# A change to a kernel

A Trainium2 kernel in raw Bass. Each change is traced through the code before it is run; then its result is given, and at the end why.

## The inputs

From the reference program:

~~~python
D_MODEL = 4096
BATCH = 1
SEQ = 256
DEPTH = 1
MLA_HEADS = 16
Q_LORA_RANK = 1024
KV_LORA_RANK = 512
QK_NOPE_DIM = 128
QK_ROPE_DIM = 64
QK_HEAD_DIM = QK_NOPE_DIM + QK_ROPE_DIM
V_HEAD_DIM = 128
MLA_WIDTH = MLA_HEADS * V_HEAD_DIM
ROPE_THETA = 10000.0
Q_BLOCK = 128
DIL_GROUPS = ((128, 1), (512, 4), (2048, 16))
N_DIL_GROUPS = 3
DSWA_HEADS_PER_GROUP = 8
DSWA_HEADS = N_DIL_GROUPS * DSWA_HEADS_PER_GROUP
DSWA_HEAD_DIM = 128
DSWA_QKV_WIDTH = DSWA_HEADS * DSWA_HEAD_DIM
DSWA_WIDTH = DSWA_HEADS_PER_GROUP * DSWA_HEAD_DIM
REL_BUCKETS = 32
REL_MAX_DISTANCE = 1024
DEEPNORM_ALPHA = (2.0 * DEPTH) ** 0.25
DEEPNORM_BETA = (8.0 * DEPTH) ** -0.25
LN_EPS = 1e-5
RMS_EPS = 1e-6
NEG_INF = -1e30
IN_SPLITS = (
    Q_LORA_RANK,
    KV_LORA_RANK + QK_ROPE_DIM,
    DSWA_QKV_WIDTH,
    DSWA_QKV_WIDTH,
    DSWA_QKV_WIDTH,
    MLA_WIDTH,
    DSWA_WIDTH,
    D_MODEL,
    D_MODEL,
)
IN_WIDTH = sum(IN_SPLITS)
DSWA_V_START = IN_OFFSETS[3]
~~~

The reference program's inputs, by name, type and shape:

~~~text
x: float32 [1, 256, 4096]
emb_ln_g: float32 [4096]
emb_ln_b: float32 [4096]
rel_bias: float32 [32, 24]
w_in: float32 [1, 4096, 22080]
q_a_norm_g: float32 [1, 1024]
w_q_b: float32 [1, 1024, 3072]
kv_a_norm_g: float32 [1, 512]
w_kv_b: float32 [1, 512, 4096]
w_o_mla: float32 [1, 2048, 4096]
w_o_dswa: float32 [1, 1024, 4096]
w_out: float32 [1, 4096, 4096]
ln_g: float32 [1, 4096]
ln_b: float32 [1, 4096]
~~~

## The kernel

This version passes the check below. Parts that the changes do not touch are left out, as marked.

~~~python
import numpy as np
from contextlib import ExitStack, contextmanager
import concourse.bass as bass
from concourse import mybir
F32 = mybir.dt.float32
F32R = mybir.dt.float32r
ALU = mybir.AluOpType
ACT = mybir.ActivationFunctionType
AX = mybir.AxisListType
P = 128
D = 4096
SEQ = 256
TT = SEQ // P
Q_RANK, KV_RANK = 1024, 512
# ... lines 15 to 27 left out
COL_DQ = COL_KVA + KV_RANK + ROPE
# ... lines 29 to 34 left out
RES, LEN = TT, P
NDR, NDL = 2 * RES - 1, 2 * LEN - 1
ROWLEN = NDR * NDL
PITCH = 768
CW = 512
RING = 4
XPARTS = D // CW
AHEAD = 3
Z_CUTS = (0, 2, 4, 8, 16, 24, 32)
WARM = 3
KT = D // P
QUAD = CW // HD
UNIT_Q = 2 * QHD
KV_PAIRS, OTHER_PAIRS, GATE_PAIRS = 6, 4, 7
PAIRS = KV_PAIRS + OTHER_PAIRS + GATE_PAIRS
QUADS = KT // 2
BLOCK_COLS = [COL_DK + CW * n for n in range(2 * KV_PAIRS)] + [COL_DQ + 4 * CW, COL_DQ + 5 * CW, COL_GD, COL_GD + CW] \
    + [COL_GM + CW, COL_GM + 2 * CW, COL_GM + 3 * CW, COL_RD + 7 * CW] \
    + [COL_RM + CW * n for n in range(8)] + [COL_RD + CW * n for n in range(1, 7)]
# ... lines 54 to 63 stand in the diff
    return (0, 2)[g] if g < 2 else (g - NQ + 1) % HIS
def hi_user_before(g):
    users = [n for n in range(max(0, g - 2 * HIS), g) if hi_buffer(n) == hi_buffer(g)]
    return users[-1] if users else None
def sevens_before(g):
    return sum(is_seven(n) for n in range(g))
def splits_before(g):
    return g + sevens_before(g)
def pair_loads(p):
    return [(0, 2, BLOCK_COLS[2 * p])] if BLOCK_COLS[2 * p + 1] == BLOCK_COLS[2 * p] + CW else \
        [(i, 1, BLOCK_COLS[2 * p + i]) for i in range(2)]
def quad_arrivals(g):
    return 16 * sum(len(pair_loads(n // QUADS)) for n in range(g % RAWS, g + 1, RAWS))
def first_sums(g):
    return 16 * sum(is_seven(n) for n in range(g % RAWS, g + 1, RAWS))
def gated_pieces(p):
    if p < KV_PAIRS + OTHER_PAIRS - 1:
        return ()
    return (1, 2) if p == KV_PAIRS + OTHER_PAIRS - 1 else (1, 2, 4)
# ... lines 83 to 93 left out
def bucket_table():
# ... lines 95 to 103 left out
    for g, (window, dil) in enumerate(GROUPS):
# ... lines 105 to 111 left out
class Section:
    def __init__(self, name, turns, chunks):
        self.name, self.turns, self.chunks = name, turns, chunks
        self.per_slot, self.per_chunk = sum(c.slots for c in chunks), len(chunks)
def sections():
# ... lines 117 to 121 left out
    half = (KV_RANK + ROPE) // 2
# ... lines 123 to 126 left out
    out = [
        Section("start", None,
                [full(COL_QA, 0, "hT")]
                + [Chunk("in", COL_KVA + half * n, 0, "h", KT // 2, 2, half, s) for n, s in ((0, "qa0"), (1, "kva0"))]
                + [full(COL_QA + CW, 0, "kva1")]),
# ... lines 132 to 144 left out
    for s in out:
        s.slot0, s.chunk0 = slot, chunk
        slot += s.per_slot * (s.turns or 1)
        chunk += s.per_chunk * (s.turns or 1)
        assert s.slot0 % RING == 0 and s.per_slot % RING == 0
        assert s.turns is None or s.per_chunk % 2 == 0
    return out, slot, chunk
SECTIONS, NSLOTS, NCHUNKS = sections()
SEC = {s.name: s for s in SECTIONS}
# ... lines 154 to 162 left out
def slots_of(section):
    n = 0
    for ci, c in enumerate(section.chunks):
        for j in range(c.slots):
            yield c, ci, j, n
            n += 1
class Steps:
    def __init__(self, engine, sem):
        self.engine, self.sem, self.n, self.i, self.per = engine, sem, 0, None, 0
    def enter(self, i, per):
        self.i, self.per, self.base = i, per, self.n
    def leave(self, turns_):
        if self.i is not None:
            assert self.n - self.base == self.per, (self.sem, self.n - self.base)
            self.n = self.base + self.per * turns_
            self.i = None
    def done(self, ins):
        ins.then_inc(self.sem, 1)
        self.n += 1
    def wait(self):
# ... lines 183 to 189 stand in the diff
ROWS = ROWS_LO + 3
def z_piece_of(k):
    return [n for n, end in enumerate(Z_CUTS[1:]) if k < end][0]
def bias_dmas(head):
    return TT if head < QUAD else 1
def bias_arrivals(head):
    return 16 * sum(bias_dmas(n) for n in range(head + 1) if n % 2 == head % 2)
def program(nc, x, emb_g, emb_b, rel_bias, w_in, qa_g, w_qb, kva_g, w_kvb, w_om, w_od, w_out, ln_g, ln_b, out):
    ident_c = nc.inline_tensor(np.eye(P, dtype=np.float32), name="identity_const").ap()
    rope_c = nc.inline_tensor(rope_table(), name="rope_const").ap()
    bucket_c = nc.inline_tensor(bucket_table(), name="bucket_const").ap()
    group_c = nc.inline_tensor(np.repeat(np.eye(NG, dtype=np.float32), GH, axis=1), name="group_const").ap()
# ... lines 202 to 207 stand in the diff
        base = (nc.sbuf_base + 31) // 32 * 32
# ... lines 209 to 218 stand in the diff
        oper_lo = sb("oper_lo", OPER + 32 * K, [P, KT, SEQ], F32R)
        w_raw = sb("w_raw", RINGS, [P, RING, 2 * CW])
        w_hi = sb("w_hi", RINGS + 16 * K, [P, RING, 2 * CW], F32R)
        w_lo = sb("w_lo", RINGS + 32 * K, [P, RING, 2 * CW], F32R)
        x_sb = sb("x_sb", R_A, [P, TT, D])
        am_hi = sb("am_hi", R_A, [P, MLA_HEADS, SEQ], F32R)
        am_lo = sb("am_lo", R_A + 16 * K, [P, MLA_HEADS, SEQ], F32R)
        resid = sb("resid", R_A, [P, TT, D])
        bucket_sb = sb("bucket_sb", R_B, [BUCKETS + NG, ROWLEN])
# ... lines 228 to 242 stand in the diff
        b_hi = sb("b_hi", R_B, [P, GH, SEQ], F32R)
        b_lo = sb("b_lo", R_B + 8 * K, [P, GH, SEQ], F32R)
        ln_g_row = sb("ln_g_row", R_B, [P, D])
        h_val = sb("h_val", R_C, [P, 4, SEQ])
        gm_sb = sb("gm_sb", R_C, [P, TT, MLA_W])
        gm_sig = sb("gm_sig", R_A, [P, 3, TT, CW])
        kva_hi = sb("kva_hi", R_C + 16 * K, [P, KV_RANK // P, SEQ], F32R)
        kva_lo = sb("kva_lo", R_C + 20 * K, [P, KV_RANK // P, SEQ], F32R)
        qa_sb = sb("qa_sb", R_C + 24 * K, [P, TT, Q_RANK])
        q_nope = sb("q_nope", R_C + 24 * K, [P, TT, 2, NOPE])
        q_rope = sb("q_rope", R_C + 26 * K, [P, TT, 2, ROPE])
        v_sb = sb("v_sb", R_C + 27 * K, [P, TT, 2, HD])
        qn_hi = sb("qn_hi", R_C + 29 * K, [P, 2, SEQ], F32R)
        a_sb = sb("a_sb", R_C, [P, TT, CW])
        dv_sb = sb("dv_sb", R_C + 4 * K, [P, TT, CW])
        dqT = sb("dqT", R_C + 8 * K, [P, QUAD, SEQ])
        dkT = sb("dkT", R_C + 12 * K, [P, QUAD, SEQ])
        o_sb = sb("o_sb", R_C + 16 * K, [P, NG, TT, QUAD, HD])
        gate_sb = sb("gate_sb", R_C + 28 * K, [P, TT, CW])
        dk_sb = sb("dk_sb", R_C + 28 * K, [P, TT, CW])
        ln_raw = sb("ln_raw", R_C, [ROWS, D])
        ln_rows_sb = sb("ln_rows_sb", R_C + 16 * K, [ROWS, D], F32R)
        o = SMALL
        ident = sb("ident", o, [P, P])
        rope_sb = sb("rope_sb", o + 512, [P, 2, TT, ROPE])
        kpeT = sb("kpeT", o + 1536, [P, SEQ], F32R)
        NV = 2 * KT + Q_RANK // P + KV_RANK // P
        gains = sb("gains", o + 2560, [P, NV])
        stat = sb("stat", o + 2880, [P, 16])
        pair = sb("pair", o + 3264, [P, TT, 2])
# ... lines 273 to 280 left out
        kva_sb = sb("kva_sb", TAIL + 1024, [P, TT, KV_RANK + ROPE])
# ... lines 282 to 293 left out
        qrope = sb("qrope", R_C + 31 * K, [P, TT, 2, ROPE])
# ... lines 295 to 298 left out
        stage = [sb(f"stage{n}", R_B + (4 + 8 * n) * K, [P, TT, CW]) for n in range(2)]
# ... lines 300 to 306 left out
        acc = [ctx.enter_context(nc.psum_tensor(f"acc{n}", [P, TT, CW], F32)) for n in range(2)]
        BK = [ctx.enter_context(nc.psum_tensor(f"bank{n}", [P, CW], F32)) for n in range(4)]
        bA, bB, bC, bD = BK
        def sem(name):
            return ctx.enter_context(nc.semaphore(name))
        w_loaded = [sem(f"w_loaded{n}") for n in range(RING)]
        w_hi_ready, w_lo_ready, slot_done, acc_free = (sem(n) for n in ("w_hi_ready", "w_lo_ready", "slot_done", "acc_free"))
        x_loaded = [sem(f"x_loaded{n}") for n in range(XPARTS)]
        consts_loaded, bias_in = sem("consts_loaded"), sem("bias_in")
        vector_step, pool_step, sqrt_ready, var_ready = (sem(n) for n in ("vector_step", "pool_step", "sqrt_ready", "var_ready"))
        gains_ps, gains_ready = sem("gains_ps"), sem("gains_ready")
        z_ready, hT_ps, hT_hi, hT_val, hT_lo = (sem(n) for n in ("z_ready", "hT_ps", "hT_hi", "hT_val", "hT_lo"))
        rows_ps, rows_ready, rows_ready2, rows_stored = (sem(n) for n in ("rows_ps", "rows_ready", "rows_ready2", "rows_stored"))
        sumsq_ready, normed, nT_ps, nT_hi, nT_val, nT_lo = (sem(n) for n in ("sumsq_ready", "normed", "nT_ps", "nT_hi", "nT_val", "nT_lo"))
        kpe_roped, kpe_ps, kpe_hi_ready, kpe_lo_ready = (sem(n) for n in ("kpe_roped", "kpe_ps", "kpe_hi_ready", "kpe_lo_ready"))
        gate_sig, gm_loaded, gm_gated = sem("gate_sig"), sem("gm_loaded"), sem("gm_gated")
        (q_evac, q_roped, qnT_ps, qpT_ps, knT_ps, qn_hi_ready, qp_hi_ready, kn_hi_ready, qk_lo_ready, scores, negmax, probs_ready,
         probsT_ps, probsT0, probsT1, o_ps, gated_ready, gT_ps, am_hi_ready, am_lo_ready) = (
            sem(n) for n in ("q_evac", "q_roped", "qnT_ps", "qpT_ps", "knT_ps", "qn_hi_ready", "qp_hi_ready", "kn_hi_ready",
                             "qk_lo_ready", "scores", "negmax", "probs_ready", "probsT_ps", "probsT0", "probsT1", "o_ps",
                             "gated_ready", "gT_ps", "am_hi_ready", "am_lo_ready"))
        (dT_ps, dTA_ready, dTB_ready, dscores, dnegmax, dprobs_ready, dprobsT_ps, dprobsT_ready, do_ps, do_ready,
         mdiff_ready, mexp_ready, mix_ready, bT_ps, b_hi_ready, b_lo_ready) = (
            sem(n) for n in ("dT_ps", "dTA_ready", "dTB_ready", "dscores", "dnegmax", "dprobs_ready", "dprobsT_ps",
                             "dprobsT_ready", "do_ps", "do_ready", "mdiff_ready", "mexp_ready", "mix_ready", "bT_ps",
                             "b_hi_ready", "b_lo_ready"))
        dk_loaded, dv_loaded, dq_loaded, gd_loaded, ym_stored = (
            sem(n) for n in ("dk_loaded", "dv_loaded", "dq_loaded", "gd_loaded", "ym_stored"))
        sig_m_loaded, ym_loaded = ([sem(f"{name}{n}") for n in range(2)] for name in ("sig_m_loaded", "ym_loaded"))
        bias_loaded = [sem(f"bias_loaded{n}") for n in range(2)]
        (r_sig, merged, mT_ps, m_hi, m_lo, h_done, ln_zeroed, ln_raw_loaded, ln_hi, ln_lo,
         last_ps, last_taken, shift_ready, shift_ps, shift_rows_ready, offsets_ps, y_done, stored) = (
            sem(n) for n in ("r_sig", "merged", "mT_ps", "m_hi", "m_lo", "h_done",
# ... lines 340 to 346 stand in the diff
            sem(n) for n in ("t_step", "t_made", "t_hi_ready", "t_lo_ready", "sum_step", "sums_ready", "q_hi_ready", "q_lo_ready",
                             "quad_done", "p1_out", "u_done", "c_done", "c_gated", "blocks_stored", "fourth_stored", "raw_free",
                             "sig_d_loaded"))
        emb_loaded, x_again, ln_g_loaded = ([sem(f"{name}{n}") for n in range(2)] for name in ("emb_loaded", "x_again", "ln_g_loaded"))
        x_rows = x[0].rearrange("(p t) d -> p t d", t=TT)
        out_rows = out[0].rearrange("(p t) d -> p t d", t=TT)
        weights = {"in": w_in[0], "qb": w_qb[0], "kvb": w_kvb[0], "om": w_om[0], "od": w_od[0], "out": w_out[0]}
        left = {"h": (oper_hi, oper_lo), "qa": (qa_hi, qa_lo), "kva": (kva_hi, kva_lo), "am": (am_hi, am_lo),
                "b": (b_hi, b_lo)}
        block = ctx.enter_context(nc.Block())
        def tok(t):
            return slice(t * P, (t + 1) * P)
        def offsets(t, n):
            return (acc[0][:, 0, :], acc[0][:, 1, :], bA[:, :], bB[:, :], bC[:, :], acc[1][:, 0, :], acc[1][:, 1, :])[(t * LAST_BLOCKS + n) % 7]
        def store(engine, t, first, n):
            cols = slice(first * CW, (first + n) * CW)
            engine.wait_ge(y_done, t * LAST_BLOCKS + first + n)
            engine.dma_start(out_rows[:, t, cols], resid[:, t, cols]).then_inc(stored, 16)
        side_banks = [b[:, :] for b in BK]
        acc_banks = [acc[n][:, t, :] for n in range(2) for t in range(TT)]
# ... lines 367 to 370 left out
        def slot_index(section, i, n):
            return at(i, section.per_slot, section.slot0 + n)
        def chunk_index(section, i, ci):
            return at(i, section.per_chunk, section.chunk0 + ci)
        def wait_slot_done(engine, section, i, n):
            engine.wait_ge(slot_done, at(i, section.per_slot, section.slot0 + n + 1))
        def wait_before_rewrite(engine, semaphore, section, i, n):
            if i is not None or section.slot0 + n >= RING:
                engine.wait_ge(semaphore, at(i, section.per_slot, section.slot0 + n - RING + 1))
        def merge_block(i, c):
            return 7 if c.side == "yd_last" else int(c.side[2:])
        def merged_tiles(i, c, j):
            return slice(4 * merge_block(i, c) + 2 * (j - 2), 4 * merge_block(i, c) + 2 * (j - 1))
        def chunk_ahead(si, n):
            s = SECTIONS[si]
            if n < s.per_slot:
                return [c for c, ci, j, m in slots_of(s) if m == n][0]
            if si + 1 == len(SECTIONS) or s.name == "start":
                return None
            c = SECTIONS[si + 1].chunks[0]
            assert s.turns is None or (c.kt, c.width) == (s.chunks[0].kt, s.chunks[0].width)
            return c
        @block.sync
        def _(sp):
            for n in range(XPARTS):
                cols = slice(n * D // XPARTS, (n + 1) * D // XPARTS)
                sp.dma_start(x_sb[:, :, cols], x_rows[:, :, cols]).then_inc(x_loaded[n], 16)
            sp.wait_ge(x_loaded[XPARTS - 4], 16)
            def quad_loads():
                for g in range(NQ):
# ... lines 401 to 410 stand in the diff
                        sp.wait_ge(raw_free, g - RAWS - (g - RAWS) // QUADS)
                    for i, n, col in pair_loads(p):
                        rows = w_in[0][2 * q * P:(2 * q + 2) * P, col:col + n * CW]
                        sp.dma_start(q_raw[g % RAWS].rearrange("p (a i) n -> p a (i n)", a=2)[:, :, i * CW:(i + n) * CW],
                                     rows.rearrange("(a p) n -> p a n", p=P)).then_inc(q_loaded[g % RAWS], 16)
                sp.wait_ge(quad_done, NQ - 2)
            for s in SECTIONS:
                if s.name == "gates":
                    quad_loads()
                with turns(nc, sp, s) as i:
                    first = [c.col if i is None else sp.snap(i * c.per + c.col) for c in s.chunks]
                    bare = [m for c, _, j, m in slots_of(s) if i is not None and j == 0 and c.col == 0]
                    for c, ci, j, n in slots_of(s):
                        if n not in bare:
                            wait_before_rewrite(sp, w_lo_ready, s, i, n + 1 if n + 1 in bare else n)
                        if s.name == "gates" and n == 3:
                            sp.wait_ge(quad_done, NQ - 1)
                        rows = weights[c.w][j * c.kt * P:(j + 1) * c.kt * P]
                        cols = rows[:, bass.ds(first[ci], c.width)]
                        ring = w_raw[:, n % RING, 0:c.kt * c.width].rearrange("p (a n) -> p a n", a=c.kt)
                        sp.dma_start(ring, cols.rearrange("(a p) n -> p a n", p=P)).then_inc(w_loaded[n % RING], 16)
            for piece in LAST_STORES[0::2]:
                store(sp, *piece)
            sp.wait_ge(stored, 16 * len(LAST_STORES))
        @block.tensor
        def _(pe):
            def product(s, i, c, ci, j, n):
                if j == 0 and (i is not None or s.chunk0 + ci >= 2):
                    pe.wait_ge(acc_free, at(i, s.per_chunk, s.chunk0 + ci - 1))
                pe.wait_ge(w_lo_ready, at(i, s.per_slot, s.slot0 + n + 1))
                hi, lo = left[c.left]
                result = acc[(s.chunk0 + ci) % 2]
# ... lines 443 to 452 left out
                ins.then_inc(slot_done, 1)
# ... lines 454 to 457 left out
            def direct_quad(p, q):
                g = p * QUADS + q
                raw_lo, hi = q_low[g % RAWS], q_hi[hi_buffer(g)]
                banks = direct_banks(p)
                pe.wait_ge(q_lo_ready, splits_before(g + 1))
                if q:
# ... lines 464 to 466 left out
                    ins.then_inc(raw_free, 1)
                    for i, t, a in parts:
                        y, k = banks[2 * i + t], 2 * q + a
                        pe.matmul(y, oper_hi[:, k, tok(t)], hi[:, 2 * a + i, :], start=False, stop=False)
                        ins = pe.matmul(y, oper_lo[:, k, tok(t)], hi[:, 2 * a + i, :], start=False, stop=q == QUADS - 1 and a == 1)
# ... lines 472 to 485 left out
            def seven_quad(p, q):
                g, n = p * QUADS + q, SEVEN.index(q)
                raw_lo, hi = q_low[g % RAWS], q_hi[hi_buffer(g)]
                sum_lo = q_sum_low[sevens_before(g) % 2]
                first, last = n == 0, n == len(SEVEN) - 1
                p2, p3, p4, x = direct_banks(p)
                p1, p6, p7, p5 = mixed_banks(p)
                if p == 0 and first:
                    pe.wait_ge(acc_free, 4)
                    pe.wait_ge(t_lo_ready, len(SEVEN))
# ... lines 496 to 499 left out
                four = ((p1, oper_hi[:, k1, tok(0)], oper_lo[:, k1, tok(0)]), (p5, t_hi[:, n, 0, :], t_lo[:, n, 0, :]),
                        (p2, oper_hi[:, k2, tok(0)], oper_lo[:, k2, tok(0)]), (p4, t_hi[:, n, 3, :], t_lo[:, n, 3, :]))
                for m, (y, b_hi_, b_lo_) in enumerate(four):
                    ins = pe.matmul(y, b_hi_, raw_lo[:, m, :], start=m < 2 and first, stop=False)
                ins.then_inc(raw_free, 1)
                for m, (y, b_hi_, b_lo_) in enumerate(four):
# ... lines 506 to 508 left out
                three(p6, t_hi[:, n, 2, :], t_lo[:, n, 2, :], hi[:, 4, :], sum_lo[:, 0, :], first, last)
                three(p7, t_hi[:, n, 1, :], t_lo[:, n, 1, :], hi[:, 5, :], sum_lo[:, 1, :], first, last)
                three(p3, oper_hi[:, k2, tok(1)], oper_lo[:, k2, tok(1)], hi[:, 6, :], sum_lo[:, 2, :], False, False).then_inc(quad_done, 1)
            def column_pairs():
                pe.wait_ge(nT_val, KV_RANK // P)
                pe.wait_ge(kpe_lo_ready, 1)
                for p in range(PAIRS):
                    for q in range(QUADS):
                        if q in SEVEN:
# ... lines 518 to 522 left out
            def last_slots(s, j0):
                for t in range(TT):
                    for j in range(j0, KT // 2):
                        if t == 0:
                            pe.wait_ge(w_lo_ready, s.slot0 + j + 1)
                        for a in range(2):
                            k, y = 2 * j + a, acc[1][:, t, :]
# ... lines 530 to 545 left out
            def first_product(j, c):
# ... lines 547 to 552 left out
                for a in range(2):
                    for t in range(TT):
                        y, k = acc[0][:, t, :], 2 * j + a
# ... lines 556 to 560 left out
                for a in range(2):
                    for t in range(TT):
                        y, k = acc[0][:, t, :], 2 * j + a
                        ins = pe.matmul(y, oper_lo[:, k, tok(t)], wh[a], start=False, stop=k == KT - 1)
                ins.then_inc(slot_done, 1)
# ... lines 566 to 582 left out
            def mla_side(step, unit1, head1, chunks):
                if step == 1:
                    pe.wait_ge(q_roped, unit1)
                    pe.wait_ge(acc_free, chunks)
# ... lines 587 to 630 left out
            def heads_T(g, i, free):
                pe.wait_ge(acc_free, free)
# ... lines 633 to 635 left out
                for n, (src, bank) in enumerate(((dk_sb, bA), (dk_sb, bB), (a_sb, bC), (a_sb, bD))):
# ... lines 637 to 675 left out
            def side(s, i, c, ci, j):
                if c.side == "qa0" and j == 2:
                    bias_rows()
                elif c.side == "kva1":
# ... lines 680 to 685 left out
                    if j == 8:
                        pe.wait_ge(kpe_roped, 1)
                        for t in range(TT):
                            ins = pe.transpose(bC[0:ROPE, tok(t)], kva_sb[:, t, KV_RANK:KV_RANK + ROPE], ident)
                        ins.then_inc(kpe_ps, 1)
                elif c.side == "qa1":
# ... lines 692 to 694 left out
                    if 6 <= j < 10:
                        norm_pair(qa_sb, j - 6, j - 4)
                elif c.side == "gm0" and j == 0:
                    pe.wait_ge(kpe_lo_ready, 1)
                elif c.side in ("mla", "mla_kv", "mla_last"):
                    step = j + 4 if c.side == "mla_kv" else j
                    unit = i if i is not None else MLA_HEADS // 2 - (1 if c.side == "mla_last" else 2)
                    mla_side(step, unit + 1, unit * 2 + 1, unit * 2 + SEC["mla"].chunk0)
# ... lines 703 to 716 left out
                        for t in range(TT):
                            f = 2 * (j - 2) + hh
                            ins = pe.transpose(BK[j - 2][:, hh * SEQ + t * P:hh * SEQ + (t + 1) * P],
                                               ym[merge_block(i, c) % 2][:, t, f * P:(f + 1) * P], ident)
                    ins.then_inc(mT_ps, 1)
            pe.wait_ge(consts_loaded, 80)
            pe.transpose(bD[:, 0:NV], vecs[:, :], ident[0:NV, 0:NV]).then_inc(gains_ps, 1)
            pe.wait_ge(x_loaded[XPARTS - 2], 16)
            for n in range(WARM):
                pe.matmul(bC[:, :], ident[:, :], ident.rearrange("p (a n) -> p a n", a=1).broadcast_to([P, CW // P, P]), start=True, stop=True)
            for s in SECTIONS:
                if s.name == "gates":
                    column_pairs()
                with turns(nc, pe, s) as i:
                    for c, ci, j, n in slots_of(s):
                        if c.side == "hT":
                            if j == 1:
                                pe.wait_ge(gains_ready, 1)
                            first_product(j, c)
# ... lines 736 to 741 stand in the diff
                            pe.wait_ge(b_lo_ready, GH // 2)
                        if s.name == "out0":
                            pe.wait_ge(m_lo, j + 1)
                        if s is SECTIONS[-1] and j >= c.slots - RING:
                            if j == c.slots - RING:
                                last_slots(s, j)
                            continue
                        product(s, i, c, ci, j, n)
                        side(s, i, c, ci, j)
            def shift_to_rows(t):
                pe.wait_ge(shift_ready, t + 1)
                pe.transpose(bD[0:ROWS, tok(t)], shift_cols[:, t, 0:ROWS], ident).then_inc(shift_ps, 1)
            def offset_block(t, n):
                e = t * LAST_BLOCKS + n
                if e == 0:
                    pe.wait_ge(ln_lo, 4)
                pe.wait_ge(shift_rows_ready, t + 1)
                if e in (5, 6):
                    pe.wait_ge(last_taken, e - 4)
# ... lines 761 to 772 left out
        def _(act):
# ... lines 774 to 778 left out
            def split_hi(s, i, c, n):
                act.wait_ge(w_loaded[n % RING], at(i, s.per_slot // RING * 16, ((s.slot0 + n) // RING + 1) * 16))
                wait_before_rewrite(act, slot_done, s, i, n)
# ... lines 782 to 800 left out
            def t_high(n):
                act.wait_ge(t_made, n + 1)
                act.activation(t_hi[:, n, :, :], t_val[:, :, :], ACT.Copy).then_inc(t_hi_ready, 1)
            def quad_high(g):
                r, h = g % RAWS, hi_buffer(g)
                if hi_user_before(g) is not None:
                    act.wait_ge(quad_done, hi_user_before(g) + 1)
                elif g:
                    act.wait_ge(w_lo_ready, SEC["start"].per_slot)
                    act.wait_ge(slot_done, SEC["start"].per_slot - 1)
                if is_seven(g):
# ... lines 812 to 814 left out
                act.activation(q_hi[h][:, 0:4, :], q_raw[r][:, :, :], ACT.Copy).then_inc(q_hi_ready, 1)
                if is_seven(g):
                    act.wait_ge(sums_ready, sevens_before(g) + 1)
                    act.activation(q_hi[h][:, 4:7, :], q_sum[sevens_before(g) % 2][:, :, :], ACT.Copy).then_inc(q_hi_ready, 1)
            def first_product_out(p):
                act.wait_ge(quad_done, p * QUADS + QUADS - 1)
# ... lines 821 to 824 left out
            def gate_pair(p):
                for n in gated_pieces(p):
                    c = {1: c_sb[3], 2: c_sb[2], 4: c_first[:, :, :]}[n]
                    act.wait_ge(c_done, 4 * p + n)
                    act.activation(c, c, ACT.Sigmoid).then_inc(c_gated, 1)
            def column_pairs():
                for g in range(NQ):
                    p, q = g // QUADS, g % QUADS
# ... lines 833 to 838 left out
                act.wait_ge(quad_done, NQ - 1)
                for n in range(AHEAD):
                    split_hi(SEC["gates"], None, SEC["gates"].chunks[0], n)
                gate_pair(PAIRS - 1)
            def norm_val(gain0, b, event):
                act.wait_ge(nT_ps, event + 1)
                for a in range(2):
                    k = 2 * b + a
                    if event >= 2:
                        act.wait_ge(nT_lo, 2 * event + a - 3)
# ... lines 849 to 875 left out
            def att(g, i, j):
                kw = SEQ if g == 0 else P
                if j == 2:
                    for n, (dst, bank) in enumerate(((dkT, bA), (dqT, bC))):
# ... lines 880 to 894 left out
            def side(s, i, c, ci, j, n):
                if (c.side, j) in T_STEPS:
                    t_high(T_STEPS.index((c.side, j)))
# ... lines 898 to 900 left out
                elif c.side == "qa0" and j == 2:
# ... lines 902 to 904 left out
                elif c.side == "kva1":
                    if j == 1:
                        act.wait_ge(acc_free, 3)
                        sums_of_squares(kva_sb, KV_RANK, 0)
# ... lines 909 to 915 left out
                elif c.side == "qa1":
                    if j == 1:
                        act.wait_ge(qa_loaded, 16)
                        sums_of_squares(qa_sb, Q_RANK, 1)
# ... lines 920 to 927 left out
                elif c.side == "gm0" and j == 0:
                    wait_slot_done(act, s, i, n - 1)
                    act.activation(gm_sb[:, :, 0:CW], acc[(s.chunk0 + ci - 1) % 2][:, :, :], ACT.Sigmoid).then_inc(gate_sig, 1)
# ... lines 931 to 950 left out
                elif c.side == "rd0" and j == 0:
                    wait_slot_done(act, s, i, n - 1)
                    act.activation(sig_d, acc[(s.chunk0 + ci - 1) % 2][:, :, :], ACT.Sigmoid).then_inc(r_sig, 1)
# ... lines 954 to 976 left out
            for si, s in enumerate(SECTIONS):
# ... lines 978 to 994 left out
        def _(dve):
            steps = Steps(dve, vector_step)
            def split_lo(s, i, c, n):
                dve.wait_ge(w_hi_ready, at(i, s.per_slot, s.slot0 + n + 1))
                wait_before_rewrite(dve, slot_done, s, i, n)
# ... lines 1000 to 1027 left out
            def evacuate(s, i, n, pieces):
# ... lines 1029 to 1031 left out
                ins.then_inc(acc_free, 1)
            def t_values(n):
                k = 2 * SEVEN[n]
# ... lines 1035 to 1037 left out
                dve.tensor_tensor(h_pair[:, :, :], oper_hi[:, k:k + 2, :].bitcast(F32), oper_lo[:, k:k + 2, :].bitcast(F32),
                                  ALU.add).then_inc(t_step, 1)
                b11, b12, b21, b22 = (h_pair[:, a, tok(t)] for a in range(2) for t in range(TT))
                t1, t3, t2, t4 = (t_val[:, m, :] for m in range(4))
# ... lines 1042 to 1049 left out
            def t_low(n):
                dve.wait_ge(t_hi_ready, n + 1)
                dve.tensor_tensor(t_lo[:, n, :, :], t_val[:, :, :], t_hi[:, n, :, :].bitcast(F32), ALU.subtract).then_inc(t_lo_ready, 1)
            def quad_sums(g):
                r, m = g % RAWS, sevens_before(g)
                raw, out_ = q_raw[r], q_sum[m % 2]
                dve.wait_ge(s1_made[r], first_sums(g))
                if m >= 2:
                    before = [n for n in range(g) if is_seven(n)][-2]
# ... lines 1059 to 1063 left out
            def quad_low(g):
                r, h = g % RAWS, hi_buffer(g)
                dve.wait_ge(q_hi_ready, splits_before(g) + 1)
                if is_seven(g):
                    dve.wait_ge(sums_ready, sevens_before(g) + 1)
                dve.tensor_tensor(q_low[r], q_raw[r], q_hi[h][:, 0:4, :].bitcast(F32), ALU.subtract).then_inc(q_lo_ready, 1)
                if is_seven(g):
# ... lines 1071 to 1073 left out
            def mixed_out(p):
                p1, p6, p7, p5 = mixed_banks(p)
                c0, c1, c2, c3 = c_sb
                dve.wait_ge(p1_out, p + 1)
                dve.tensor_tensor(c1, c0, p6, ALU.add).then_inc(u_done, 1)
                dve.wait_ge(u_done, 4 * p + 1)
                dve.tensor_tensor(c2, c1, p7, ALU.add).then_inc(u_done, 1)
                dve.wait_ge(u_done, 4 * p + 2)
                dve.tensor_tensor(c1, c1, p5, ALU.add).then_inc(u_done, 1)
                dve.tensor_tensor(c3, c2, p5, ALU.add).then_inc(u_done, 1)
            def direct_out(p):
                p2, p3, p4, x = direct_banks(p)
                c0, c1, c2, c3 = c_sb
                dve.wait_ge(quad_done, (p + 1) * QUADS)
                dve.wait_ge(u_done, 4 * (p + 1))
                dve.tensor_tensor(c3, x, c3, ALU.add).then_inc(c_done, 1)
                dve.tensor_tensor(c2, p4, c2, ALU.add).then_inc(c_done, 1)
                dve.tensor_tensor(c0, p2, c0, ALU.add).then_inc(c_done, 1)
                dve.tensor_tensor(c1, p3, c1, ALU.add).then_inc(c_done, 1)
# ... lines 1093 to 1111 stand in the diff
                direct_out(PAIRS - 1)
                split_lo(SEC["gates"], None, SEC["gates"].chunks[0], 2)
            def scale_latent(src, width, event, part):
                if part == 0:
                    dve.wait_ge(sumsq_ready, TT * event)
                    dve.tensor_scalar(stat[:, 0:2], stat[:, 4:6], 1.0 / width, RMS_EPS, ALU.mult, ALU.add).then_inc(var_ready, 1)
                elif part == 1:
                    after_root(event + 1)
                else:
                    for t in range(TT):
                        ins = dve.tensor_scalar(src[:, t, 0:width], src[:, t, 0:width], stat[:, 6 + t:7 + t], None, ALU.mult)
                    ins.then_inc(normed, 1)
            def norm_split(hi, lo, b, event):
                for a in range(2):
                    k, v = 2 * b + a, n_val[:, (2 * event + a) % 4, :]
                    dve.wait_ge(nT_val, 2 * event + a + 1)
                    dve.tensor_copy(hi[:, k, :], v).then_inc(nT_hi, 1)
                    dve.wait_ge(nT_hi, 2 * event + a + 1)
                    dve.tensor_tensor(lo[:, k, :], v, hi[:, k, :].bitcast(F32), ALU.subtract).then_inc(nT_lo, 1)
            def silu(dst, src, sigmoids):
                dve.wait_ge(gate_sig, sigmoids)
                dve.tensor_tensor(dst, dst, src, ALU.mult).then_inc(acc_free, 1)
# ... lines 1134 to 1171 left out
            def evacuate_q(s, i, n):
                wait_slot_done(dve, s, i, n - 1)
                a = acc[SEC["unit0"].chunk0 % 2][:, :, 0:UNIT_Q].rearrange("p t (h d) -> p t h d", h=2)
                unit1 = at(i, 1, {"unit0": 1, "mla": 2, "mla7": 8}[s.name])
                dve.tensor_copy(q_nope, a[:, :, :, 0:NOPE])
                dve.tensor_copy(q_rope, a[:, :, :, NOPE:QHD]).then_inc(acc_free, 1)
            def evacuate_kv(s, i, n):
                wait_slot_done(dve, s, i, n - 1)
                a = acc[(SEC["unit0"].chunk0 + 1) % 2][:, :, :].rearrange("p t (h x d) -> p t h x d", h=2, x=2)
# ... lines 1181 to 1183 left out
                ins.then_inc(acc_free, 1)
            def att(g, s, i, j):
                kw = SEQ if g == 0 else P
                if j == 2:
                    for n, (dst, bank) in enumerate(((dkT, bB), (dqT, bD))):
# ... lines 1189 to 1216 left out
            def side(s, i, c, ci, j, n):
                prev = acc[(s.chunk0 + ci - 1) % 2]
                free1 = chunk_index(s, i, ci)
                if (c.side, j) in T_STEPS:
                    t_values(T_STEPS.index((c.side, j)))
                if (c.side, j - 1) in T_STEPS:
                    t_low(T_STEPS.index((c.side, j - 1)))
# ... lines 1224 to 1228 left out
                elif c.side == "kva0":
                    half = (KV_RANK + ROPE) // 2
                    if j == 0:
                        evacuate(s, i, n, [(kva_sb[:, :, 0:half], prev[:, :, 0:half])])
                elif c.side == "kva1":
                    half = (KV_RANK + ROPE) // 2
                    if j == 0:
                        evacuate(s, i, n, [(kva_sb[:, :, half:2 * half], prev[:, :, 0:half])])
                    if j in (3, 4, 5):
                        scale_latent(kva_sb, KV_RANK, 1, j - 3)
                    if j in (6, 7):
                        norm_split(kva_hi, kva_lo, j - 6, j - 6)
# ... lines 1241 to 1244 left out
                elif c.side == "qa0":
                    if j == 0:
                        evacuate(s, i, n, [(qa_sb[:, :, 0:CW], prev[:, :, :])])
# ... lines 1248 to 1251 left out
                elif c.side == "qa1":
                    if j in (3, 4, 5):
                        scale_latent(qa_sb, Q_RANK, 2, j - 3)
# ... lines 1255 to 1291 left out
                elif c.side == "rd0" and j == 0:
                    dve.wait_ge(r_sig, 1)
                    dve.sem_inc(acc_free, 1)
                elif c.side[:2] == "yd":
                    if j == 0:
# ... lines 1297 to 1301 left out
                        dve.tensor_tensor(sig_d, prev[:, :, :], sig_d, ALU.mult).then_inc(acc_free, 1)
                        dve.wait_ge(ym_loaded[block % 2], 16 * (block // 2 + 1))
                        dve.wait_ge(acc_free, free1)
# ... lines 1305 to 1343 left out
            def residual(s, i, n, block0, prev):
                dve.wait_ge(slot_done, at(i, s.per_slot, s.slot0 + n))
                blocks = SEC["out"].per_chunk
# ... lines 1347 to 1349 left out
                dve.scalar_tensor_tensor(out=y, in0=y, scalar=ALPHA, in1=prev[:, :, :], op0=ALU.mult,
                                         op1=ALU.add).then_inc(acc_free, 1)
                dve.wait_ge(acc_free, at(i, blocks, SEC["out0"].chunk0 + block0 + 1))
# ... lines 1353 to 1361 left out
            def gated_out(s, i, n, m, prev):
                wait_slot_done(dve, s, i, n - 1)
                dve.wait_ge(sig_m_loaded[m % 2], at(i, 32, 16 * (m // 2 + 1)))
                dve.tensor_tensor(stage[m % 2], prev[:, :, :], stage[m % 2], ALU.mult).then_inc(acc_free, 1)
# ... lines 1366 to 1433 left out
            for si, s in enumerate(SECTIONS):
# ... lines 1435 to 1444 left out
            def last_stats(t):
# ... lines 1446 to 1450 left out
                dve.scalar_tensor_tensor(out=y, in0=y, scalar=ALPHA, in1=acc[1][:, t, :], op0=ALU.mult,
# ... lines 1452 to 1499 left out
        def _(pool):
# ... lines 1501 to 1525 left out
                    off = ROWLEN - 1 - ((n - t) * NDL + 2 * (LEN - 1))
                    src = bass.AP(tensor=bias_rows_d.tensor, offset=first + off, ap=[[1, P], [NDL, n], [1, P]])
                    pool.dma_start(dst, src).then_inc(bias_loaded[b], 16)
            pool.wait_ge(rows_ready, 1)
            pool.wait_ge(rows_ready2, 1)
            pool.wait_ge(bias_in, 64)
            pool.dma_start(bias_rows_d[:, 0:ROWLEN], rowsb[:, 0:ROWLEN]).then_inc(rows_stored, 16)
            pool.wait_ge(normed, 1)
            rotate(kva_sb[:, :, KV_RANK:KV_RANK + ROPE], ropet, kpe_roped, None)
            def first_sum(g):
                raw = q_raw[g % RAWS]
                pool.wait_ge(q_loaded[g % RAWS], quad_arrivals(g))
                p, q = g // QUADS, g % QUADS
                below = w_in[0][(2 * q + 1) * P:(2 * q + 2) * P, BLOCK_COLS[2 * p + 1]:BLOCK_COLS[2 * p + 1] + CW]
                pool.dma_start(raw[:, 1, :], below, accum_op=ALU.add).then_inc(s1_made[g % RAWS], 16)
            def store_pair(p):
                dst = blocks_d[2 * p:2 * p + 2].rearrange("i p t n -> p i t n")
                for n, (piece, c) in enumerate(((dst[:, 1, 1, :], c_sb[3]), (dst[:, 1, 0, :], c_sb[2]), (dst[:, 0, :, :], c_first[:, :, :]))):
                    if (1, 2, 4)[n] in gated_pieces(p):
                        pool.wait_ge(c_gated, gated_before(p) + n + 1)
# ... lines 1546 to 1562 stand in the diff
            pool.wait_ge(quad_done, NQ)
            for k in range(3):
                pool.dma_start(gm_sb[:, :, (k + 1) * CW:(k + 2) * CW], blocks_d[GM_BLOCK + k]).then_inc(gm_loaded, 16)
            pool.wait_ge(rows_stored, 16)
            shape = [P, TT, 2, ROPE]
            for n, (turns_, chunks0) in enumerate(((None, SEC["unit0"].chunk0 + 1), (6, SEC["mla"].chunk0 + 1), (None, SEC["mla7"].chunk0 + 1))):
                def one(i):
                    pool.wait_ge(acc_free, at(i, 2, chunks0))
                    rotate(q_rope, qrope, q_roped, shape)
                if turns_ is None:
                    one(None)
                else:
                    with pool.Fori(0, turns_) as i:
                        steps.enter(i, POOL_STEPS["mla"])
                        one(i)
                    steps.leave(turns_)
            pool.wait_ge(am_lo_ready, MLA_HEADS // 2)
            def load_sig_m(n):
                if n < D // CW:
                    pool.dma_start(stage[n % 2][:, :, :], blocks_d[RM_BLOCK + n]).then_inc(sig_m_loaded[n % 2], 16)
            def store_gated(n):
                pool.wait_ge(acc_free, SEC["dswa"].chunk0 + SEC["dswa"].per_chunk * (n // 4) + n % 4 + 2)
# ... lines 1585 to 1590 left out
            for u, (quad, g) in enumerate(units):
# ... lines 1592 to 1627 left out
            first = SEC["out0"].slot0
# ... lines 1629 to 1632 left out
            for n in range(D // CW):
                cols = slice(n * CW, (n + 1) * CW)
                pool.wait_ge(slot_done, first + (KT // 2) * n)
# ... lines 1636 to 1638 left out
                for row, vec in enumerate((emb_g, emb_b)):
                    pool.dma_start(emb_rows[n % 2][:, row, :], vec[cols].rearrange("(a n) -> a n", a=1).broadcast_to([P, CW])
                                   ).then_inc(emb_loaded[n % 2], 16)
                pool.wait_ge(slot_done, first + (KT // 2) * n + 3)
                pool.dma_start(ln_g_row[:, cols], ln_g[0:1, cols].broadcast_to([P, CW])).then_inc(ln_g_loaded[n % 2], 16)
                if n == 2:
                    pool.wait_ge(ln_zeroed, 1)
                    for at_ in (0, ROWS_LO):
                        pool.dma_start(ln_raw[at_:at_ + 2, :], ln_g[0:1, :].broadcast_to([2, D])).then_inc(ln_raw_loaded, 16)
                        pool.dma_start(ln_raw[at_ + 2:at_ + 3, :], ln_b[0:1, :]).then_inc(ln_raw_loaded, 16)
def kernel(x, emb_ln_g, emb_ln_b, rel_bias, w_in, q_a_norm_g, w_q_b, kv_a_norm_g, w_kv_b, w_o_mla, w_o_dswa, w_out,
# ... lines 1650 to 1657 left out
    for name, value in given.items():
        a = np.ascontiguousarray(value)
        arrays[f"in_{name}"] = a
        args.append(nc.dram_tensor(f"in_{name}", a.shape, mybir.dt.from_np(a.dtype), kind="ExternalInput").ap())
    out = nc.dram_tensor("out_h", (1, SEQ, D), F32, kind="ExternalOutput").ap()
    program(nc, *args, out)
    return run(nc, [arrays], core_ids=[0]).results[0]["out_h"]
~~~

## The check

Each version is built for the chip and then run in the instruction-level simulator with its race detector on. The run must end, and the outputs must be finite and agree with the reference within bounds. A version can fail by a data race, a semaphore race, a deadlock, NaN or inf, wrong values, a read of memory that it has not written, or a refusal by the build. The simulator fills memory that was never written with NaN and refuses most reads of bytes that still belong to an earlier tile.

## Change 1, to the kernel above

~~~diff
--- before.py
+++ after.py
@@ -54,10 +54,10 @@
 K_BLOCK, V_BLOCK, DQ_BLOCK, GD_BLOCK, GM_BLOCK, RM_BLOCK = 0, KV_PAIRS, 2 * KV_PAIRS, 2 * KV_PAIRS + 2, 2 * KV_PAIRS + 4, 2 * KV_PAIRS + 8
 RD_BLOCKS = [None] + [RM_BLOCK + 7 + n for n in range(1, 7)] + [GM_BLOCK + 3]
 QUADS = KT // 2
-SEVEN = (2, 4, 5, 7, 9, 11, 13, 14)
+SEVEN = (2, 4, 5, 7, 8, 10, 11, 13, 14)
 NQ = PAIRS * QUADS
 RAWS, HIS = 6, 3
-QA_RAW = RAWS - 1
+KVA_RAW, QA_RAW = 2, RAWS - 1
 def is_seven(g):
     return g % QUADS in SEVEN
 def hi_buffer(g):
@@ -183,7 +183,7 @@
         self.engine.wait_ge(self.sem, at(self.i, self.per, self.n))
 VECTOR_STEPS = {"mla": 3, "dswa": 37, "out": 8}
 POOL_STEPS = {"mla": 2}
-T_STEPS = (("qa0", 5), ("qa0", 8), ("qa0", 11), ("qa0", 14), ("kva0", 4), ("kva0", 8), ("kva0", 12), ("kva1", 12))
+T_STEPS = (("qa0", 5), ("qa0", 8), ("qa0", 11), ("qa0", 14), ("kva0", 3), ("kva0", 6), ("kva0", 9), ("kva0", 12), ("kva1", 12))
 LAST_BLOCKS = D // CW
 LAST_STORES = tuple((t, first, n) for t in range(TT) for first, n in ((0, 1), (1, 2), (3, 2), (5, 2), (7, 1)))
 ROWS_LO = 32
@@ -202,6 +202,7 @@
     blocks_d = nc.dram_tensor("pair_blocks", (2 * PAIRS, P, TT, CW), F32).ap()
     gated_mla_d = nc.dram_tensor("gated_mla", (D // CW, P, TT, CW), F32).ap()
     qa_d = nc.dram_tensor("latent_queries", (P, TT, Q_RANK), F32).ap()
+    kva_d = nc.dram_tensor("latent_keys", (P, 2, KV_RANK // P, SEQ), F32).ap()
     bias_rows_d = nc.dram_tensor("bias_rows", (NG * GH, PITCH), F32).ap()
     with ExitStack() as ctx:
         K = 1024
@@ -209,10 +210,9 @@
         OPER = base
         RINGS = OPER + 64 * K
         R_A = RINGS + 48 * K
-        R_B = R_A + 36 * K
+        R_B = R_A + 40 * K
         R_C = R_B + 16 * K
-        R_D = R_C + 32 * K
-        SMALL = R_D + 8 * K
+        SMALL = R_C + 32 * K
         def sb(name, at_, shape, dt=F32):
             return nc.alloc_sbuf_tensor_at(name, shape, dt, offset=at_).ap()
         oper_hi = sb("oper_hi", OPER, [P, KT, SEQ], F32R)
@@ -228,15 +228,15 @@
         rowsb = sb("rowsb", R_B + 4 * K, [NG * GH, PITCH])
         relb = sb("relb", R_B + 8 * K, [BUCKETS + NG, NG * GH])
         t_hi = sb("t_hi", R_A, [P, len(SEVEN), 4, P], F32R)
-        t_lo = sb("t_lo", R_A + 16 * K, [P, len(SEVEN), 4, P], F32R)
-        h_pair = sb("h_pair", R_A + 32 * K, [P, 2, SEQ])
-        t_val = sb("t_val", R_A + 34 * K, [P, 4, P])
-        q_raw = [sb(f"q_raw{n}", at_, [P, 4, CW]) for n, at_ in enumerate((R_B, R_B + 8 * K, RINGS + 32 * K, RINGS + 40 * K, R_D, R_C + 24 * K))]
-        q_low = [sb(f"q_low{n}", at_, [P, 4, CW], F32R) for n, at_ in enumerate((R_B, R_B + 8 * K, RINGS + 32 * K, RINGS + 40 * K, R_D, R_C + 24 * K))]
+        t_lo = sb("t_lo", R_A + 2 * len(SEVEN) * K, [P, len(SEVEN), 4, P], F32R)
+        h_pair = sb("h_pair", R_A + 4 * len(SEVEN) * K, [P, 2, SEQ])
+        t_val = sb("t_val", R_A + (4 * len(SEVEN) + 2) * K, [P, 4, P])
+        q_raw = [sb(f"q_raw{n}", at_, [P, 4, CW]) for n, at_ in enumerate((R_B, R_B + 8 * K, R_C + 16 * K, RINGS + 32 * K, RINGS + 40 * K, R_C + 24 * K))]
+        q_low = [sb(f"q_low{n}", at_, [P, 4, CW], F32R) for n, at_ in enumerate((R_B, R_B + 8 * K, R_C + 16 * K, RINGS + 32 * K, RINGS + 40 * K, R_C + 24 * K))]
         q_hi = [sb(f"q_hi{n}", at_, [P, 7, CW], F32R) for n, at_ in enumerate((R_C, RINGS, RINGS + 14 * K))]
         q_sum = [sb(f"q_sum{n}", SMALL + 3328 + n * 6 * K, [P, 3, CW]) for n in range(2)]
         q_sum_low = [sb(f"q_sum_low{n}", SMALL + 3328 + n * 6 * K, [P, 3, CW], F32R) for n in range(2)]
-        c_first = sb("c_first", R_A + 32 * K, [P, 2, CW])
+        c_first = sb("c_first", R_A + 4 * len(SEVEN) * K, [P, 2, CW])
         c_sb = [c_first[:, 0, :], c_first[:, 1, :], sb("c_third", R_C + 14 * K, [P, CW]), sb("c_fourth", RINGS + 28 * K, [P, CW])]
         qa_hi = sb("qa_hi", R_B, [P, Q_RANK // P, SEQ], F32R)
         qa_lo = sb("qa_lo", R_B + 8 * K, [P, Q_RANK // P, SEQ], F32R)
@@ -340,7 +340,7 @@
                              "ln_zeroed", "ln_raw_loaded", "ln_hi", "ln_lo", "last_ps", "last_taken", "shift_ready", "shift_ps",
                              "shift_rows_ready", "offsets_ps", "y_done", "stored"))
         q_loaded = [sem(f"q_loaded{n}") for n in range(RAWS)]
-        qa_stored, qa_loaded = sem("qa_stored"), sem("qa_loaded")
+        qa_stored, qa_loaded, kva_stored, kva_loaded = (sem(n) for n in ("qa_stored", "qa_loaded", "kva_stored", "kva_loaded"))
         s1_made = [sem(f"s1_made{n}") for n in range(RAWS)]
         (t_step, t_made, t_hi_ready, t_lo_ready, sum_step, sums_ready, q_hi_ready, q_lo_ready, quad_done, p1_out, u_done, c_done,
          c_gated, blocks_stored, fourth_stored, raw_free, sig_d_loaded) = (
@@ -401,10 +401,12 @@
                     p, q = g // QUADS, g % QUADS
                     if g == 0:
                         sp.wait_ge(rows_stored, 16)
-                    elif g in (2, 3):
-                        sp.wait_ge(slot_done, SEC["start"].per_slot - (2 if g == 2 else 0))
+                    elif g == KVA_RAW:
+                        sp.wait_ge(kva_stored, 32)
+                    elif g in (3, 4):
+                        sp.wait_ge(slot_done, SEC["start"].per_slot - (2 if g == 3 else 0))
                     elif g == QA_RAW:
-                        sp.wait_ge(qa_stored, 16)
+                        sp.wait_ge(qa_stored, 32)
                     elif g >= RAWS and (g - RAWS) % QUADS == 0:
                         sp.wait_ge(quad_done, g - RAWS + 1)
                     elif g >= RAWS:
@@ -736,6 +738,7 @@
                             continue
                         if s.name == "unit0" and j == 0:
                             pe.wait_ge(nT_lo, (Q_RANK + KV_RANK) // P)
+                            pe.wait_ge(kva_loaded, 32)
                         if c.left == "am" and j == 0:
                             pe.wait_ge(am_lo_ready, MLA_HEADS // 2)
                         if c.left == "b" and j == 0:
@@ -1093,19 +1096,19 @@
             def column_pairs():
                 for g in range(NQ):
                     p, q = g // QUADS, g % QUADS
-                    sums_late = p > 0 and q == SEVEN[0] + 1
+                    sums_late = q == SEVEN[0] + 1 if p else q == 1
                     if g + 1 < NQ and is_seven(g + 1) and not sums_late:
                         quad_sums(g + 1)
                     if p and q == 2:
                         direct_out(p - 1)
                     quad_low(g)
-                    if sums_late:
+                    if g == 1:
+                        dve.wait_ge(slot_done, SEC["start"].per_slot)
+                        dve.tensor_copy(qa_sb[:, :, CW:2 * CW], acc[1][:, :, :]).then_inc(acc_free, 1)
+                    if sums_late and is_seven(g + 1):
                         quad_sums(g + 1)
                     if p and q == 0:
                         mixed_out(p - 1)
-                    if g == 1:
-                        dve.wait_ge(slot_done, SEC["start"].per_slot)
-                        dve.tensor_copy(qa_sb[:, :, CW:2 * CW], acc[1][:, :, :]).then_inc(acc_free, 1)
                 mixed_out(PAIRS - 1)
                 for n in range(2):
                     split_lo(SEC["gates"], None, SEC["gates"].chunks[0], n)
@@ -1546,17 +1549,27 @@
                     else:
                         pool.wait_ge(c_done, 4 * p + (1, 2, 4)[n])
                     pool.dma_start(piece, c).then_inc(blocks_stored if n else fourth_stored, 16)
+            pool.wait_ge(acc_free, 1)
+            pool.dma_start(qa_d[:, :, 0:CW], qa_sb[:, :, 0:CW]).then_inc(qa_stored, 16)
+            pool.wait_ge(nT_lo, KV_RANK // P)
+            pool.dma_start(kva_d[:, 0, :, :], kva_hi[:, :, :].bitcast(F32)).then_inc(kva_stored, 16)
+            pool.dma_start(kva_d[:, 1, :, :], kva_lo[:, :, :].bitcast(F32)).then_inc(kva_stored, 16)
             for g in range(NQ):
                 if is_seven(g):
                     first_sum(g)
                 if g == SEVEN[0]:
                     pool.wait_ge(acc_free, 4)
-                    pool.dma_start(qa_d[:, :, :], qa_sb[:, :, :]).then_inc(qa_stored, 16)
+                    pool.dma_start(qa_d[:, :, CW:2 * CW], qa_sb[:, :, CW:2 * CW]).then_inc(qa_stored, 16)
                 if g >= QUADS and g % QUADS == SEVEN[4]:
                     store_pair(g // QUADS - 1)
-            last_user = NQ - 1 - (NQ - 1 - QA_RAW) % RAWS
-            pool.wait_ge(raw_free, last_user - last_user // QUADS)
-            pool.dma_start(qa_sb[:, :, :], qa_d[:, :, :]).then_inc(qa_loaded, 16)
+            for buffer in (KVA_RAW, QA_RAW):
+                last_user = NQ - 1 - (NQ - 1 - buffer) % RAWS
+                pool.wait_ge(raw_free, last_user - last_user // QUADS)
+                if buffer == QA_RAW:
+                    pool.dma_start(qa_sb[:, :, :], qa_d[:, :, :]).then_inc(qa_loaded, 16)
+                else:
+                    pool.dma_start(kva_hi[:, :, :].bitcast(F32), kva_d[:, 0, :, :]).then_inc(kva_loaded, 16)
+                    pool.dma_start(kva_lo[:, :, :].bitcast(F32), kva_d[:, 1, :, :]).then_inc(kva_loaded, 16)
             store_pair(PAIRS - 1)
             pool.wait_ge(fourth_stored, 16 * PAIRS)
             pool.wait_ge(blocks_stored, 32 * PAIRS)
~~~

### Trace

1. The hunks in order.
   - `SEVEN` goes from 8 to 9 entries; `KVA_RAW = 2` is new and `QA_RAW` stays 5.
   - `T_STEPS` goes to 9 entries (kva0 at 3, 6, 9, 12).
   - `kva_d` is a new DRAM tensor.
   - Region A grows from 36K to 40K, `R_D` goes, and `SMALL` follows R_C.
   - `t_lo`, `h_pair`, `t_val` and `c_first` move. `q_raw`/`q_low` 2 now sits on R_C+16K; 3 and 4 sit on RINGS+32K and +40K.
   - `kva_stored` and `kva_loaded` are new.
   - SP: first-load waits per buffer. PE: `kva_loaded` at unit0.
   - DVE: `sums_late` and the place of the qa copy.
   - Pool: a split qa store, a kva store, two restores.

2. Layout. `t_hi` is 9·4·128·4 = 18K, and `t_lo` runs 18K to 36K. `h_pair` takes 36K–38K, `t_val` 38K–40K and `c_first` 36K–40K, so all end at region A's 40K. `c_first` replaces h_pair/t_val as before. `SMALL` moves down by 4K (92K to 88K past R_A), so space shrinks. Omitted lines could still name `R_D`; that is not visible and is not counted.

3. Do the moved raw buffers overlap live data? Buffer 2 covers R_C+16K..24K, exactly `kva_hi` (4·256·4 = 4K) and `kva_lo` (4K). `q_hi[0]` ends at R_C+14K, `c_third` at 16K, and buffer 5 begins at 24K. Buffer 3 covers w_lo slots 0,1 and buffer 4 slots 2,3. SP at g=3 waits `slot_done` per_slot−2, which leaves only slots 2,3 unread; g=4 waits per_slot. Each wait moved with its buffer.

4. Is the kva save complete before buffer 2 is filled? Pool waits `nT_lo` ≥ 4. `norm_split(kva_hi, kva_lo, j - 6, j - 6)` at kva1 j=6,7 gives two increments each, and each `lo` follows its `hi` by a wait on `nT_hi`, so at 4 all eight slices are written. Two DMAs raise `kva_stored` to 32 and SP waits 32 before g=2. The Trainium skill warns that an intermediate count of DMAs sharing a semaphore proves nothing; here only the full total of both is awaited.

5. The qa save. Chunk 0's evacuation at qa0 j=0 is `acc_free` 1 and writes columns 0:CW; Pool stores them after that. Columns CW:2CW come from DVE at g=1, the fourth increment, and Pool waits 4. The counts agree with chunks 0..3 and with `acc[1]` for chunk 3. SP at g=5 waits `qa_stored` 32, the sum of both.

6. Startup cycle? SP loads 0 and 1, then waits for kva_stored, which needs Pool past `nT_lo` 4, all from the start section. DVE: quad_low(0), quad_low(1), the copy, then quad_sums(2). The copy waits for PE's start slots, which depend on no quad. quad_sums(2) waits for first_sum(2), which needs load 2. Pool's qa store waits for `acc_free` 4, made before quad_sums(2). Load 5 needs that store; loads 3,4 do not. No ring of waits forms.

7. Sum order on DVE. For p=0 `sums_late` is q==1, and the guard `is_seven(g + 1)` holds for g+1=2. At q=3, p=0, sums(4) goes before quad_low(3). For p>0, q=3 is late and 4 is in SEVEN. Every seven quad gets one call, before its own quad_low overwrites the raw bytes.

8. Double-buffered sums with nine per pair: the parity now flips between pairs. ACT, DVE and PE all index by `sevens_before(g) % 2`. For a middle trip at g+1=p·16+8, the seven quads before are 5 and 7, so the quad two back is 5, whose low part DVE has already made. For g+1=p·16+2 it is the prior pair's 13. Both are reachable.

9. Pool now calls store_pair at q=8 instead of 9, before first_sum(10). It needs `c_done` from direct_out(p−1), issued by DVE at q==2, long before any need of 10. For gated pieces it needs ACT's `gate_pair`, whose place is in left-out lines. A gate only after quad_high(10) would stall; nothing printed shows that.

10. T steps. Steps at kva0 3,6,9,12 give `t_low` at 4,7,10,13, and kva1 12 gives 13, all inside 16 slots. Both engines find the index in the same tuple. PE's `t_lo_ready` wait is `len(SEVEN)` = 9, matching nine calls. x_sb under t_hi/t_lo is the same kind of reuse, and the first four steps keep their places.

11. Last users. NQ=272. Buffer 2: 271 − 269%6 = 266, so raw_free 266−16=250. Buffer 5: 271−2=269, so 253. raw_free skips q=0 only: after quad n it is n − n//16, which agrees. Quad 266 has q=10, a seven quad; its raw_free rides on the last of the four raw matmuls, and later products read `hi` and the sums. The Trainium skill states that matmuls complete in program order.

12. Tail overlap with the gates ring. Buffers 3 and 4 last serve 267 and 268. `split_lo` 0..2 needs `w_hi_ready`, which ACT gives after quad_done 271, so quads through 270 are done. This closes.

13. Is the reload ordered after the save in DRAM? Same-queue order does not prove this read after a write, by the Trainium skill. The chain is kva_stored 32 to SP, load 2, `q_loaded[2]`, Pool's first_sum(2). For qa it is qa_stored 32, load 5, `q_loaded[5]`, first_sum(5), with 5 in SEVEN. Both hold.

14. Readers of the restored kva: only products with left "kva", first in unit0. `pe.wait_ge(kva_loaded, 32)` stands at j==0 there, the total of both loads, and later sections follow on PE. The restore is a plain F32 copy through bitcast of already rounded words, so no casting DMA arises. Whether the builder objects to a matmul operand of F32R last written by such a DMA, the Trainium skill does not say.

15. Weighing. No printed line shows a fault. The riskiest access is the kva reload into R_C+16K, closed by raw_free 250 before it and `kva_loaded` 32 after it. Remaining doubts are the unseen gate placement and a builder view of F32R. The forecast is a pass.

Verdict before the run: it passes the check (chance of passing: 77 in 100).

### Result

The version passed the check. It also gave the right result on a Trainium2 chip.

## Why change 1 passed

A near version read memory that it had not written, or went out of bounds:

~~~text
RuntimeError: Attempt to read data for sbuf tensor kva_both_97 (id: 54) accessed memory that's potentially conflicting with
  - kva_hi_95 (line 217, 
~~~

From that version to this one:

~~~diff
--- before.py
+++ after.py
@@ -249,5 +249,4 @@
         kva_hi = sb("kva_hi", R_C + 16 * K, [P, KV_RANK // P, SEQ], F32R)
         kva_lo = sb("kva_lo", R_C + 20 * K, [P, KV_RANK // P, SEQ], F32R)
-        kva_both = sb("kva_both", R_C + 16 * K, [P, 2, KV_RANK // P, SEQ])
         qa_sb = sb("qa_sb", R_C + 24 * K, [P, TT, Q_RANK])
         q_nope = sb("q_nope", R_C + 24 * K, [P, TT, 2, NOPE])
@@ -404,5 +403,5 @@
                         sp.wait_ge(rows_stored, 16)
                     elif g == KVA_RAW:
-                        sp.wait_ge(kva_stored, 16)
+                        sp.wait_ge(kva_stored, 32)
                     elif g in (3, 4):
                         sp.wait_ge(slot_done, SEC["start"].per_slot - (2 if g == 3 else 0))
@@ -740,5 +739,5 @@
                         if s.name == "unit0" and j == 0:
                             pe.wait_ge(nT_lo, (Q_RANK + KV_RANK) // P)
-                            pe.wait_ge(kva_loaded, 16)
+                            pe.wait_ge(kva_loaded, 32)
                         if c.left == "am" and j == 0:
                             pe.wait_ge(am_lo_ready, MLA_HEADS // 2)
@@ -1554,5 +1553,6 @@
             pool.dma_start(qa_d[:, :, 0:CW], qa_sb[:, :, 0:CW]).then_inc(qa_stored, 16)
             pool.wait_ge(nT_lo, KV_RANK // P)
-            pool.dma_start(kva_d[:, :, :, :], kva_both[:, :, :, :]).then_inc(kva_stored, 16)
+            pool.dma_start(kva_d[:, 0, :, :], kva_hi[:, :, :].bitcast(F32)).then_inc(kva_stored, 16)
+            pool.dma_start(kva_d[:, 1, :, :], kva_lo[:, :, :].bitcast(F32)).then_inc(kva_stored, 16)
             for g in range(NQ):
                 if is_seven(g):
@@ -1569,5 +1569,6 @@
                     pool.dma_start(qa_sb[:, :, :], qa_d[:, :, :]).then_inc(qa_loaded, 16)
                 else:
-                    pool.dma_start(kva_both[:, :, :, :], kva_d[:, :, :, :]).then_inc(kva_loaded, 16)
+                    pool.dma_start(kva_hi[:, :, :].bitcast(F32), kva_d[:, 0, :, :]).then_inc(kva_loaded, 16)
+                    pool.dma_start(kva_lo[:, :, :].bitcast(F32), kva_d[:, 1, :, :]).then_inc(kva_loaded, 16)
             store_pair(PAIRS - 1)
             pool.wait_ge(fourth_stored, 16 * PAIRS)
~~~

The easiest place to break was the save and restore of the latent keys in the last hunk, because their 8 KiB at `R_C + 16 * K` is lent to `q_raw[2]`. The near version stored through `kva_both`, a third tensor on those bytes. Its message says the read for `kva_both_97` touches memory "potentially conflicting with" `kva_hi_95`: `norm_split` had written the bytes as `kva_hi` and `kva_lo`, so the read under another name was refused. That rule comes from the message and the stated check.

Here the store reads `kva_hi[:, :, :].bitcast(F32)` and `kva_lo[:, :, :].bitcast(F32)`, views of the writing tensors. The restore writes those same names, so the products in unit0 read bytes last written under `kva_hi` and `kva_lo`. What a restore through `kva_both` would have met is not run; likely the same refusal at the matmul.

Splitting each transfer doubles the increments, so SP waits `kva_stored` 32 and PE waits `kva_loaded` 32, the totals of two DMAs of 16. Before the restore, Pool waits `raw_free` 266 − 16 = 250, the last raw read of buffer 2.

The trace in hindsight. Step 4 (both stores, total 32) and step 14 (restore before unit0's read) decide it, with steps 11 and 13 ordering the reload. The trace never tests the rule the near version broke, that the store must read under the names that wrote the bytes. Step 14 only touches it through its F32R doubt, which the result settles: the bitcast restore is accepted. Step 9's doubt about the place of `gate_pair` is settled too, since no stall occurred. Step 9 rested on left-out lines, as did step 14's "first in unit0", since the chunks of that section are not printed.

To carry over. When a change saves and restores a buffer lent to another tensor, check that each DMA reads and writes through the name that the producer wrote and the consumer reads, not a new alias over the same bytes, and that split DMAs raise the waits to their full total.
